# A change to a kernel

A Trainium2 kernel in Tile. Each change is traced through the code before it is run; then its result is given, and at the end why.

## The inputs

From the reference program:

~~~python
D_MODEL = 2048
BATCH = 1
SEQ = 256
DEPTH = 1
CTX_LEN = 256
GRID_W = 64
HEAD_DIM = D_MODEL // 16
N_HEADS_A = 8
N_KV_A = 2
GQA_GROUP = N_HEADS_A // N_KV_A
WINDOW = 128
BLOCK = 128
N_HEADS_B = 8
NB_ROWS = 8
NB_COLS = 16
D_FF = ((8 * D_MODEL // 3 + 255) // 256) * 256
CONV_W = 3
ROPE_BASE = 10000.0
EPS = 1e-6
NEG_INF = -1e30
W_QA = N_HEADS_A * HEAD_DIM
W_KA = N_KV_A * HEAD_DIM
W_B = N_HEADS_B * HEAD_DIM
SPLIT_WIDTHS = (W_QA, W_KA, W_KA, W_B, W_B, W_B, D_MODEL, D_MODEL)
SPLIT_POINTS = tuple(sum(SPLIT_WIDTHS[:i + 1]) for i in range(len(SPLIT_WIDTHS) - 1))
D_IN = sum(SPLIT_WIDTHS)
kernel_name = 'hybrid_dit_window_gqa_natten_convffn'
_drawn_inputs = setup_inputs
def setup_inputs(seed: int = 0) -> dict:
    key = jax.random.key(seed)
    ks = jax.random.split(key, 20)
    def nrm(k, shape, scale):
        return jax.random.normal(k, shape, jnp.float32) * scale
    def gain(k):
        return 1.0 + nrm(k, (DEPTH, D_MODEL), 0.05)
    return {
        'x': nrm(ks[0], (BATCH, SEQ, D_MODEL), 1.0),
        'c': nrm(ks[1], (BATCH, D_MODEL), 1.0),
        'ctx': nrm(ks[2], (BATCH, CTX_LEN, D_MODEL), 1.0),
        'c_ctx': nrm(ks[3], (D_MODEL,), 1.0),
        'w_mod': nrm(ks[4], (DEPTH, D_MODEL, 6 * D_MODEL), D_MODEL ** -0.5),
        'b_mod': nrm(ks[5], (DEPTH, 6 * D_MODEL), 0.01),
        'g_attn_pre': gain(ks[6]),
        'g_attn_post': gain(ks[7]),
        'g_ffn_pre': gain(ks[8]),
        'g_ffn_post': gain(ks[9]),
        'w_in': nrm(ks[10], (DEPTH, D_MODEL, D_IN), D_MODEL ** -0.5),
        'sink_a': nrm(ks[11], (DEPTH, N_HEADS_A), 1.0),
        'rpb_b': nrm(ks[12], (DEPTH, N_HEADS_B, 2 * NB_ROWS - 1, 2 * NB_COLS - 1), 0.5),
        'w_br_a': nrm(ks[13], (DEPTH, W_QA, D_MODEL), W_QA ** -0.5),
        'w_br_b': nrm(ks[14], (DEPTH, W_B, D_MODEL), W_B ** -0.5),
        'w_o': nrm(ks[15], (DEPTH, D_MODEL, D_MODEL), D_MODEL ** -0.5),
        'w_up': nrm(ks[16], (DEPTH, D_MODEL, 2 * D_FF), D_MODEL ** -0.5),
        'conv_w': nrm(ks[17], (DEPTH, CONV_W, 2 * D_FF), CONV_W ** -0.5),
        'conv_b': nrm(ks[18], (DEPTH, 2 * D_FF), 0.01),
        'w_down': nrm(ks[19], (DEPTH, D_FF, D_MODEL), D_FF ** -0.5),
    }
def setup_inputs(seed=0):
    import zlib
    import numpy as np
    out = dict(_drawn_inputs(seed))
    spreads = {}
    factors = {'b_mod': 2.933, 'sink_a': 8.0, 'conv_b': 8.0}
    for name, (base, spread) in spreads.items():
        noise = np.random.default_rng([zlib.crc32(name.encode()), seed]).standard_normal(out[name].shape)
        drawn = base * np.exp(spread * noise) if base else spread * noise
        out[name] = jnp.asarray(drawn.astype(out[name].dtype))
    for name, factor in factors.items():
        out[name] = (out[name] * factor).astype(out[name].dtype)
    return out
~~~

## The kernel

This version passes the check below. Parts that the changes do not touch are left out, as marked.

~~~python
from contextlib import ExitStack
import numpy as np
import concourse.bass as bass
import concourse.tile as tile
from concourse import mybir
from concourse._compat import with_exitstack
from concourse.masks import make_identity
F32 = mybir.dt.float32
F32R = mybir.dt.float32r
AF = mybir.ActivationFunctionType
ALU = mybir.AluOpType
P = 128
D = 2048
KT = D // P
# ... lines 15 to 21 left out
FT = DFF // P
NMOD = 96
EPS = 1e-6
NEG = -1e30
GRID = 64
NEAR = 416
SCALE = HD ** -0.5
C_BMOD = 0
C_GPRE1 = 96
C_GPOST1 = 112
C_GPRE2 = 128
C_GPOST2 = 144
C_CW = 160
C_CB = C_CW + 3 * 2 * FT
C_SINK = C_CB + 2 * FT
NCOL = C_SINK + NHA
B_V = 0
B_Q = 10
B_BR = B_Q + 16
B_WO = B_BR + 48
B_UP = B_WO + 16
B_DN = B_UP + 88
NBLK = B_DN + 44
NK1 = 6
NK2 = NKVA + NHB - NK1
ND = 8
NE = 6
SW = (KT - ND) * P // 4
# ... lines 50 to 56 stand in the diff
SEQ_O = "DSDSDSDD"
AHEAD = [(h, p) for h in range(2) for p in range(NS) if p not in OWN]
NSUM = len(AHEAD)
SUMS_UP = [3, *range(4, FT, 2), 37]
def direct_tile(j):
    return j if j < J0 else j - 2 * NS
def is_folded(j):
    return J0 <= j < J0 + 2 * NS
def kept(p):
    return p - sum(q < p for q in LATE)
def block_of_sum(n):
    h, p = AHEAD[n]
    return B_DN + h * len(SEQ) + [i for i, kind in enumerate(SEQ) if kind == "S"][p]
@with_exitstack
def layer_kernel(ctx, tc, xc, xt, ccol, crow, wm_sc, wm_sd, wm_sh, wm_b, cols, wk, wkt, ws, rope, mask_a, bias_b, out):
    nc = tc.nc
    sync = nc.sync
    cp = ctx.enter_context(tc.tile_pool(name="cp", bufs=1))
    wp = ctx.enter_context(tc.tile_pool(name="wp", bufs=2))
    up = ctx.enter_context(tc.tile_pool(name="up", bufs=2))
    ps = ctx.enter_context(tc.tile_pool(name="ps", bufs=1, space=bass.MemoryType.PSUM))
    def acc(name):
        return ps.tile([P, 512], F32, tag="a", bufs=6, name=name)
    def bank(name):
        return ps.tile([P, 512], F32, tag="b", bufs=2, name=name)
    col = cp.tile([P, NCOL], F32, name="col")
    ccs = ExitStack()
    cc = ccs.enter_context(tc.tile_pool(name="ccp", bufs=1, side="right")).tile([P, KT, 32], F32, name="cc")
# ... lines 85 to 104 left out
    nc.scalar.activation(cc[:, :, 0:2], c2, AF.Silu)
    x1d = tc.dram_tile([S, D], F32, name="x1d")
    sild = tc.dram_tile([2 * KT, P], F32, name="sild")
    ggd = tc.dram_tile([2, KT, P], F32, name="ggd")
    shd = tc.dram_tile([3, D], F32, name="shd")
    sumd = [tc.dram_tile([P, 2048], F32, name=f"sumd{n}") for n in range(NSUM)]
    nraw = [0]
    nmod = [0]
    def raw_block(src, shape=(P, 2048), parts=1):
        nraw[0] += 1
        r = wp.tile([P, 2048], F32, tag="raw", bufs=4, name=f"raw{nraw[0]}")
        n = int(np.prod(shape[1:]))
        v = r[:, :n]
        for q in range(0, n, n // parts):
            w = slice(q, q + n // parts) if parts > 1 else slice(None)
            sync.dma_start(out=v[:, w] if len(shape) == 2 else v.rearrange("p (a b) -> p a b", a=shape[1]), in_=src[:, w] if parts > 1 else src)
        return v
    def split(hi, lo, src, after=None):
        with ExitStack() as es:
            if after:
                es.enter_context(tc.issue_after(after[0]))
            a_ = nc.scalar.activation(hi, src, AF.Copy)
        with ExitStack() as es:
            if after:
                es.enter_context(tc.issue_after(after[1]))
            v_ = nc.vector.tensor_tensor(out=lo, in0=src, in1=hi, op=ALU.subtract)
        return a_.ins, v_.ins
    def halves(r, off, pool=None, after=None):
# ... lines 133 to 139 stand in the diff
        half(slice(0, n // 2), after)
        if after and after[2:]:
            after[2].append(lambda after: half(slice(n // 2, n), after))
        else:
            half(slice(n // 2, n), after)
        return h, lo
    srcs = [(wk[k, :, : NK1 * P], (P, NK1 * P)) for k in range(2)]
    srcs += [(wk[2 * g : 2 * g + 2, :, : NK1 * P].rearrange("k p n -> p k n"), (P, 2, NK1 * P)) for g in range(1, 8)]
    b0 = len(srcs)
    srcs += [(ws[i], (P, 2048)) for i in range(NBLK)]
    raws, parts, nblk, place, queue, last = {}, {q: None for q in range(b0)}, [b0], {}, {}, []
    sum_of = {b0 + block_of_sum(n): n for n in range(NSUM)}
    wsum, folding, before_high, sum_end = {}, [], [], []
    def load_to(i):
        for q in range(min(i, len(srcs) - 1) + 1):
            if q not in raws:
                if q in sum_of:
                    behind = SEQ[(q - b0 - B_DN - 1) % len(SEQ)] == "S"
                    if not behind:
                        wsum[q] = raw_block(sumd[sum_of[q]])
                    nraw[0] += 1
                    r = raws[q] = wp.tile([P, 2048], F32, tag="raw", bufs=4, name=f"raw{nraw[0]}")
                    for w in (slice(0, 512), slice(1024, 2048)):
                        sync.dma_start(out=r[:, w], in_=srcs[q][0][:, w])
                    if behind:
                        wsum[q] = raw_block(sumd[sum_of[q]])
                else:
                    raws[q] = raw_block(*srcs[q])
    def split_sum(q, half, after=None):
        w = slice(half * 1024, half * 1024 + 1024)
        t = [folding[0].tile([P, 1024], F32R, tag=f"t{half}{c}", bufs=1, name=f"t{half}{c}{q}") for c in "hl"]
        sum_end[:] = split(t[0][:], t[1][:], wsum[q][:, w], after)
# ... lines 172 to 178 stand in the diff
            with tc.issue_after(last[0]), tc.issue_after(last[1]):
                s_ = before_high[0]() if before_high else None
                for half in range(2):
                    split_sum(q, half, s_ and (last[0], s_))
                after = s_ and before_high[1]()
        for w in (slice(0, 512), slice(1024, 2048)):
            split(h[:, w], lo[:, w], raws[q][:, w], after)
        if q not in sum_of:
            wsum[q] = raws[q]
            for half in range(2):
                weight_sums(raws[q], half)
                if SEQ[(q - b0 - B_DN - 1) % len(SEQ)] == "D":
                    split_sum(q, half)
    def weight_sums(r, part):
        q = [r[:, n * 512 : n * 512 + 512] for n in range(4)]
        if part == 0:
            nc.vector.tensor_tensor(out=r[:, :1024], in0=r[:, :1024], in1=r[:, 512:1536], op=ALU.subtract)
            return
        nc.vector.tensor_tensor(out=q[2], in0=q[0], in1=q[2], op=ALU.add)
# ... lines 198 to 210 stand in the diff
    def act_sums(t, e, a):
        e0, e1 = e[:, :P], e[:, P:]
        t_ = [t[:, i * P : i * P + P] for i in range(4)]
        for o, x, y, op in (
            (t_[2], e0, e1, ALU.subtract), (t_[0], e1, a[:, P:], ALU.add), (t_[1], t_[0], e0, ALU.subtract),
            (t_[3], a[:, :P], t_[1], ALU.subtract)):
            v_ = nc.vector.tensor_tensor(out=o, in0=x, in1=y, op=op)
        total[:] = [t[:]]
        return v_.ins
    total = []
    tosum, nsum = [], [0]
    def load_sum():
        if nsum[0] + len(tosum) < NSUM:
            tosum.append(raw_block(ws[block_of_sum(nsum[0] + len(tosum))]))
    def sum_part(i):
        if not tosum:
            return
        weight_sums(tosum[0], i)
        if i:
            nc.gpsimd.dma_start(out=sumd[nsum[0]], in_=tosum.pop(0))
            nsum[0] += 1
    def split_to(i):
        load_to(i)
        for q in range(min(i, len(srcs) - 1) + 1):
            if q not in parts:
                d = q - b0 - B_WO
                if 0 <= d < len(SEQ_O) and SEQ_O[d] == "S":
                    folded_o(q)
                    continue
                d = q - b0 - B_DN
                if d >= 0 and SEQ[d % len(SEQ)] == "S":
                    folded(q)
                else:
                    parts[q] = halves(raws[q], 8 if q - b0 < B_Q else 0, place.get(q), queue.get(q))
# ... lines 245 to 249 left out
        return parts[i]
    def mm2(pt, wh, wl, act, k0, n, kk0, first, last, step=P, off=0):
        for i in range(n):
            a = act[:, kk0 + i]
            w = slice((k0 + i) * step + off, (k0 + i) * step + off + P)
            nc.tensor.matmul(pt[:, :], wh[:, w], a, start=first and i == 0, stop=False, skip_group_check=True)
            nc.tensor.matmul(pt[:, :S], wl[:, w], a[:, 0], start=False, stop=last and i == n - 1, skip_group_check=True)
    def add_halves(out_, pt, nm):
        t = up.tile([P, S], F32, tag="half", bufs=2, name=f"half_{nm}")
        a_ = nc.scalar.activation(t[:], pt[:, S:], AF.Copy)
        v_ = nc.vector.tensor_tensor(out=out_, in0=pt[:, :S], in1=t[:], op=ALU.add)
        return a_.ins, v_.ins
    def rstd_of(pt, dst):
        nc.scalar.activation(dst, pt, AF.Sqrt, scale=1.0 / D, bias=eps[:, 0:1])
        return nc.vector.reciprocal(dst, dst).ins
    held, mod_end = [], [48]
    def load_mod():
        if nmod[0] + len(held) < mod_end[0]:
            held.append(raw_block(wm_b[nmod[0] + len(held)]))
    def mods(n, row, ahead=1):
        for _ in range(min(n, mod_end[0] - nmod[0])):
            if not held:
                load_mod()
            r = held.pop(0)
            j = nmod[0]
            nmod[0] += 1
            if ahead:
                load_mod()
# ... lines 278 to 289 stand in the diff
        return g
    def gain_dram(i, g):
        pt = bank(f"ptg{i}")
        nc.tensor.transpose(pt[:KT, :P], g, ident[:])
        e = up.tile([P, P], F32, tag="half", bufs=2, name=f"ge{i}")
        nc.scalar.activation(e[:KT, :], pt[:KT, :P], AF.Copy)
        sync.dma_start(out=ggd[i], in_=e[:KT, :])
    def gain_row(i, dst):
        sync.dma_start(out=dst, in_=ggd[i].rearrange("a b -> (a b)").partition_broadcast(P))
    def keep_busy(n, nm, pt=None):
        pt = bank(f"busy_{nm}") if pt is None else pt
        for _ in range(n):
            p_ = nc.tensor.matmul(pt[:, :P], ident[:], ident[:], start=True, stop=True)
        return p_.ins
    zs = ExitStack()
    with ExitStack() as mx:
        hp = mx.enter_context(tc.tile_pool(name="hp", bufs=1))
        hh = hp.tile([P, 2, KT, 2, S], F32R, name="h")
        hx, hc = hh[:, 0], hh[:, 1]
        room = hc.rearrange("p k a s -> p (k a s)")
        ap = mx.enter_context(tc.tile_pool(name="ap", bufs=1))
        kT = ap.tile([P, NKVA + NHB, T2], F32, name="kT")
        with ExitStack() as at:
            ones = kT[:, 0, :P]
            nc.gpsimd.memset(ones, 1.0)
            def of(v, t):
                t = t.rearrange("p (g s) -> p g s", s=P)
                return t[:, 1:3] if v else t[:, 0:4:3]
# ... lines 318 to 382 left out
            def scale_of(k, n, ev):
# ... lines 384 to 393 left out
                for t in range(k, k + n):
                    for v in range(2):
# ... lines 396 to 404 left out
                        if k:
                            v_ = nc.vector.scalar_tensor_tensor(
                                out=h_[:, 1], in0=x_, scalar=g_, in1=h_[:, 0], op0=ALU.mult, op1=ALU.subtract)
                return a_.ins, v_.ins
            def first_low(after):
                for v in range(2):
                    with tc.issue_after(after):
                        v_ = nc.vector.scalar_tensor_tensor(
                            out=hh[:, v, 0, 1], in0=xn[:, 0, v * S : v * S + S], scalar=Gc[:, 0, v : v + 1], in1=hh[:, v, 0, 0],
                            op0=ALU.mult, op1=ALU.subtract)
                queue[0, 4 * P] = (done[0], v_.ins)
            sq_ = []
            def squares(k, after, behind=None):
                sq = sp.tile([P, 2, T2], F32, tag="sq", bufs=2, name=f"sq{k}")
                with tc.issue_after(after):
                    sq_[:] = [nc.scalar.activation(sq[:], xn[:, k : k + 2], AF.Square).ins]
                if k:
                    with ExitStack() as es:
                        if behind:
                            es.enter_context(tc.issue_after(behind))
                        nc.vector.tensor_tensor(out=sq[:, 0], in0=sq[:, 0], in1=sq[:, 1], op=ALU.add)
                    return nc.vector.tensor_tensor(out=ssq[:], in0=ssq[:], in1=sq[:, 0], op=ALU.add).ins
                return nc.vector.tensor_tensor(out=ssq[:], in0=sq[:, 0], in1=sq[:, 1], op=ALU.add).ins
            ru = {}
            def load_unit(u):
                if u < KT + KT // 2:
                    ru[u] = sp.tile([P, 2, T2], F32, tag="sq", bufs=2, name=f"ru{u}").rearrange("p a b -> p (a b)")
                    k = 2 * (u - KT)
                    sync.dma_start(
                        out=ru[u].rearrange("p (a b) -> p a b", a=2),
                        in_=wk[k : k + 2, :, NK1 * P :].rearrange("k p n -> p k n"))
            done_u = {}
            def unit(u):
                if u < KT:
                    n, raw = NK1 * P, raws[u if u < 2 else 1 + u // 2]
# ... lines 440 to 446 stand in the diff
                        first_low(done_u[u][1])
                    done_u[u] = split(
                        h[:, q : q + step], h[:, n + q : n + q + step], raw[:, o + q : o + q + step], queue.get((u, q), queue.get(u)))
                return h[:, :n], h[:, n : 2 * n]
            shrow, rsd, ndot = [], {}, [0]
            junk = kT[:, NK1:].rearrange("p a b -> p (a b)")
            def load_sd(t):
                if t < NE:
                    rsd[t] = sp.tile([P, D], F32, tag="sd", bufs=2, name=f"sd{t}")
                    sync.dma_start(out=rsd[t], in_=wm_sd[t])
            def dot(after=None):
                t, v = divmod(ndot[0], 2)
                ndot[0] += 1
                with ExitStack() as es:
                    if after:
                        es.enter_context(tc.issue_after(after))
                    d_ = nc.vector.scalar_tensor_tensor(
                        out=rsd[t][:] if v else junk, in0=rsd[t][:], scalar=1.0, in1=shrow[v], op0=ALU.mult, op1=ALU.mult,
                        accum_out=sh0[:, t, v : v + 1]).ins
                if v:
                    nc.vector.tensor_scalar(
                        out=shc[:, :2, t], in0=sh0[:, t], scalar1=col[:, C_BMOD + t : C_BMOD + t + 1], scalar2=None, op0=ALU.add)
                    if t:
                        load_sd(t + 2)
                return d_
            def keys(pk, wh, wl, o, k, part=slice(0, 3)):
                w = slice(o, o + P)
                for a, wt in ((0, wh), (0, wl), (1, wh))[part]:
                    nc.tensor.matmul(
                        pk[:], wt[:, w], hh[:, :, k, a], start=k == 0 and a == 0 and wt is wh,
# ... lines 477 to 484 left out
            for k in range(KT):
# ... lines 486 to 494 left out
                if k == 2:
                    cr = sp.tile([P, D], F32, tag="sd", bufs=2, name="cr")[: 2 * KT, :P]
# ... lines 497 to 500 left out
                if k in (6, 8):
                    shrow.append(silu_row(wp, "wl", 2, (k - 6) // 2, F32R))
# ... lines 503 to 508 left out
                if k == 12:
                    loads.close()
# ... lines 511 to 565 left out
            for k in range(KT):
# ... lines 567 to 580 left out
                if k == KT - 2:
                    split_to(b0)
                    load_to(b0 + 1)
# ... lines 584 to 610 left out
            order.close()
            for k in range(3, KT - ND + NE):
# ... lines 613 to 616 left out
                if k == 9:
                    split_to(b0 + 1)
# ... lines 619 to 621 left out
            st.close()
            ccs.close()
            vp = at.enter_context(tc.tile_pool(name="vp", bufs=1, side="right"))
            vv = vp.tile([P, 4, 1280], F32, name="vv")
            rowp = mx.enter_context(tc.tile_pool(name="rowp", bufs=1))
# ... lines 627 to 630 left out
            crb = [silu_row(rowp, "row")]
            crow_c = silu_row(cbp, "row", v=1)
            junk = cbp.tile([P, D], F32, name="junk")
            rsl, shr = {}, {}
            def late_dots(n):
                for i in range(n, n + 2):
# ... lines 637 to 639 left out
                    nc.vector.scalar_tensor_tensor(
                        out=rsl[t] if v else junk[:], in0=rsl[t], scalar=1.0, in1=crow_c[:] if v else crb[0][:],
# ... lines 642 to 652 left out
            def shift_rows():
# ... lines 654 to 659 left out
                for v in range(2):
                    shr[v] = cbp.tile([P, D], F32, tag=("row", "row1")[v], bufs=1, name=f"shr{v}")
# ... lines 662 to 671 left out
            def beside(n, keys, ahead=1):
                for _ in range(n):
# ... lines 674 to 688 left out
                    else:
                        mods(1, crb[0][:], ahead)
            nb = 0
            for c, (n0, nw, per) in enumerate(((0, 512, 4), (512, 512, 4), (1024, 256, 8))):
                pv = [acc(f"pv{c}_{i}") for i in range(4)]
                for g in range(KT // per):
                    wh, wl = block(2)
                    for kk in range(per):
# ... lines 697 to 708 left out
                        for i in range(4):
                            src, t0 = (hx, hc, hc, hx)[i], i // 2 * P
                            for q, (a, wt) in enumerate(((0, wh), (1, wh), (0, wl))):
# ... lines 712 to 718 left out
            kv.close()
# ... lines 720 to 729 left out
            def gate_done(j, i):
                def f(pg):
                    g = gq.tile([P, S], F32, tag=f"g{i}", name=f"g{j}_{i}")
                    add_halves(g[:], pg, f"g{j}_{i}")
# ... lines 734 to 760 left out
            def fill(half):
# ... lines 762 to 766 left out
                if cur:
                    (wh, wl), pq, done = cur
                    mm2(pq, wh, wl, hx, 8 * half, 8, 8 * half, half == 0, half == 1)
# ... lines 770 to 790 left out
            def scores(hd):
# ... lines 792 to 799 left out
                for qt in range(2):
                    w = slice(0, T2) if is_a else slice(T2 - NEAR, T2) if qt else slice(0, NEAR)
                    s_ps = acc(f"s{hd}_{qt}")[:, w]
# ... lines 803 to 819 left out
            def transposes(hd):
                pT = pTs[hd] = room[:, 7 * T2 : 11 * T2].rearrange("p (b a s) -> p b a s", b=4, a=2)
                for qt in range(2):
                    pt = bank(f"pt{hd}_{qt}")
                    for b in range(4):
                        nc.tensor.transpose(pt[:, b * P : b * P + P], sms[hd, qt][:, b * P : b * P + P], ident[:])
                    cs = slice(qt * P, qt * P + P)
                    split(pT[:, :, 0, cs], pT[:, :, 1, cs], pt[:].rearrange("p (b q) -> p b q", b=4))
# ... lines 828 to 844 left out
            for p in range(NH + 1):
# ... lines 846 to 861 left out
                if p in (1, 4, 7, 10):
                    with tc.issue_after(last[1]):
                        mods(1, crb[0][:])
# ... lines 865 to 868 left out
        gp = br.enter_context(tc.tile_pool(name="gp", bufs=2, side="right"))
        crb = crb[0]
        oab = hc
        def gate(j, i):
            wh, wl = block()
            pg = acc(f"pg{j}_{i}")
            mm2(pg, wh, wl, hx, 0, KT, 0, True, True)
            mods(1, crb[:])
            gate_done(j, i)(pg)
            nc.scalar.activation(sgs[j, i][:], sgs[j, i][:], AF.Sigmoid)
        for j in range(KT):
# ... lines 880 to 891 left out
            wh, wl = block()
            if j == 8:
                gr = gain_cols(0, 0, C_GPOST1, gp)
            if j == 9:
                gain_dram(0, gr)
            for i in range(2):
                pb = acc(f"pb{j}_{i}")
                mm2(pb, wh, wl, oab, i * 8, 8, i * 8, True, True)
                t = gp.tile([P, S], F32, tag="bt", name=f"bt{j}_{i}")
                add_halves(t[:], pb, f"b{j}_{i}")
# ... lines 902 to 909 left out
            if j in (1, 4, 6, 8, 10, 12):
                mods(1, crb[:])
        br.close()
    final = []
    def norm_gain(act, nk, yg, grow, ss, nm, lead, done, extra=None, more=None):
        cs2 = [slice(c * 512, c * 512 + 512) for c in range(2)]
        C = {(t, 0): acc(f"o0_{t}") for t in range(2)}
        X = {1: bank("xo1"), 6: bank("xo6"), 5: acc("xo5"), 7: acc("xo7")}
        C.update({(t, 1): acc(f"o1_{t}") for t in range(2)})
        begun = set()
        def product(key, a, wh, wl, w, stop):
            pt = C[key] if key in C else X[key]
            for q, (i, wt) in enumerate(((0, wh), (1, wh), (0, wl))):
# ... lines 923 to 925 left out
        def fold(wts, p, fz):
            (wh, wl), (ta, tb) = wts
# ... lines 928 to 931 left out
            product(1, A(0), wh, wl, sl[2], end)
            product((0, 0), A(1), wh, wl, sl[3], False)
            product((0, 1), A(6), wh, wl, sl[0], False)
# ... lines 935 to 938 left out
        def add(out_, a, b):
            nc.vector.tensor_tensor(out=out_, in0=a, in1=b, op=ALU.add)
        def folded_sums():
            y = lambda t, c: yg[:, t, cs2[c]]
# ... lines 943 to 947 left out
        def close_2(c):
            for t in range(2):
                y = yg[:, t, cs2[c]]
                add(y, C[t, c][:], y)
            for t in range(2):
                y = yg[:, t, cs2[c]]
# ... lines 954 to 957 left out
        late, d, p = [], 0, 0
        for n, kind in enumerate(SEQ_O):
            if SEQ_O[n + 1 : n + 2] == "S":
                fz = yp.tile([P, 2, 4, P], F32R, tag="fz", bufs=2, name=f"fz{n}")
                split(*(fz[:, q].rearrange("p i t -> p (i t)") for q in range(2)), zsum[:, p])
            wts = block(3)
            if late:
                late.pop(0)()
            if kind == "S":
                fold(wts, p, fz)
                p += 1
                if p == len(PO):
                    late = [folded_sums, lambda: close_2(0), lambda: close_2(1)]
# ... lines 971 to 979 left out
        for c in range(2, 4):
            py = [acc(f"py_{nm}{c}_{t}") for t in range(2)]
            cs = slice(c * 512, c * 512 + 512)
            def part(wts, g, t):
                wh, wl = wts
                for kk in range(4):
                    k = 4 * g + kk
                    w = slice(kk * 512, kk * 512 + 512)
                    for q, (a, wt) in enumerate(((0, wh), (1, wh), (0, wl))):
# ... lines 989 to 992 left out
            def close(t, after=None):
                with ExitStack() as es:
                    if after:
                        es.enter_context(tc.issue_after(after))
                    nc.scalar.activation(yg[:, t, cs], py[t][:], AF.Square, accum_out=ss[:, t, c : c + 1])
                nc.vector.tensor_tensor(out=yg[:, t, cs], in0=py[t][:], in1=grow[:, cs], op=ALU.mult)
                if more:
                    more(c, t, cs)
            n = nk // 4
            for g in range(n if c < 3 else n - lead):
                wts = block(3)
                if late:
                    late.pop(0)()
# ... lines 1006 to 1010 left out
            if c < 3:
                for t in range(2):
                    close(t)
            else:
# ... lines 1015 to 1018 left out
                for t in range(2):
# ... lines 1020 to 1022 left out
                    close(t, after)
                    after = done(t)
        return after
    def rstd_tok(ss, r):
        nc.vector.tensor_reduce(out=r, in_=ss[:, :3], axis=mybir.AxisListType.X, op=ALU.add)
        nc.vector.tensor_scalar(out=r, in0=r, scalar1=1.0 / D, scalar2=EPS, op0=ALU.mult, op1=ALU.add)
        a_ = nc.scalar.activation(r, ss[:, 3:4], AF.Sqrt, scale=1.0 / D, bias=r)
# ... lines 1030 to 1034 left out
    with ExitStack() as ys:
        yp = ys.enter_context(tc.tile_pool(name="yp", bufs=1))
        x1 = yp.tile([P, 2, D], F32, name="x1")
# ... lines 1038 to 1052 left out
        yg = yp.tile([P, 2, D], F32, name="yg")
        grow = yp.tile([P, D], F32, name="grow")
        ss = yp.tile([P, 2, 4], F32, name="ss")
        sq = yp.tile([P, 2, 3, 4], F32, name="sq")
        r = yp.tile([P, 2, 2], F32, name="r")
        m = yp.tile([P, 2, 8], F32, name="m")
        yp.tile([P, 64], F32, name="rim3")
        junk = yp.tile([P, 2, 512], F32, name="junk2")
        gain_row(0, grow)
        place[b0 + B_UP - 1] = yp
        pu, dg, last_sum = [], {}, []
        def squared(t, cs, c):
            nc.scalar.activation(junk[:, 0], x1[:, t, cs], AF.Square, accum_out=sq[:, t, 2, c : c + 1])
        def sums(c, t, cs):
            last_sum[:] = [
                nc.scalar.activation(junk[:, 0], yg[:, t, cs], AF.Square, accum_out=sq[:, t, 0, c : c + 1]).ins]
            nc.vector.scalar_tensor_tensor(
                out=junk[:, 1], in0=yg[:, t, cs], scalar=2.0, in1=x1[:, t, cs], op0=ALU.mult, op1=ALU.mult,
# ... lines 1071 to 1073 left out
            if c == 2:
                nc.vector.tensor_reduce(out=m[:, t, 4:5], in_=sq[:, t, 2], axis=mybir.AxisListType.X, op=ALU.add)
                nc.vector.tensor_scalar(out=m[:, t, 5:6], in0=m[:, t, 4:5], scalar1=-1.0, scalar2=None, op0=ALU.mult)
                nc.vector.tensor_scalar(out=m[:, t, 6:7], in0=m[:, t, 4:5], scalar1=1.0 / D, scalar2=EPS, op0=ALU.mult, op1=ALU.add)
        def residual_part(t, a, b):
            cs = slice(a, b)
            return nc.vector.scalar_tensor_tensor(
                out=x1[:, t, cs], in0=yg[:, t, cs], scalar=r[:, 0, t : t + 1], in1=x1[:, t, cs],
                op0=ALU.mult, op1=ALU.add).ins
        def scaled(t, c0, c1, act=False):
            cs, r_ = slice(c0 * P, c1 * P), r[:, 1, t : t + 1]
            if act:
                return nc.scalar.activation(yg[:, t, cs], x1[:, t, cs], AF.Copy, scale=r_).ins
            return nc.vector.tensor_scalar(out=yg[:, t, cs], in0=x1[:, t, cs], scalar1=r_, scalar2=None, op0=ALU.mult).ins
        def residual(t):
            r1, r2, v = r[:, 0, t : t + 1], r[:, 1, t : t + 1], m[:, t, 2:3]
            rstd_tok(ss[:, t], r1)
            for n in range(t, 2 * t + 1):
                dg[n] = yp.tile([P, P], F32, name=f"dg{n}")
# ... lines 1093 to 1102 left out
            a_ = nc.scalar.activation(r2, v, AF.Sqrt, scale=1.0 / D, bias=m[:, t, 6:7])
# ... lines 1104 to 1118 left out
        p_, *behind = norm_gain(zz, KT, yg, grow, ss, "o", 2, residual, beside, sums)
        zs.close()
        group = [(0,), (1, 2), (3, 4), (5, 6), (7,)] + [(j, j + 1) for j in range(8, KT, 2)]
        ptx = {}
        def turn(b, ts, js=None):
            if b not in ptx:
                ptx[b] = (acc if b % 2 else bank)(f"ptx{b}")
            for t in ts:
                for f, j in enumerate(group[b]):
# ... lines 1128 to 1132 left out
                    else:
                        nc.tensor.transpose(d, yg[:, t, j * P : j * P + P], ident[:])
# ... lines 1135 to 1140 left out
        def split_tiles(b):
            low = []
            for f, j in enumerate(group[b]):
# ... lines 1144 to 1146 left out
                hi, lo = (h2[:, j, q].rearrange("p (r c) -> p r c", c=GRID) for q in range(2))
# ... lines 1148 to 1150 left out
                low.append((j, g_, s_, px, t_, hi, lo))
            for j, g_, s_, px, t_, hi, lo in low:
                if j in (3, 7, 8, 9, 11, 15):
                    v_ = nc.vector.tensor_tensor(out=lo, in0=t_, in1=hi, op=ALU.subtract)
                else:
                    nc.vector.tensor_scalar(out=t_, in0=hi, scalar1=s_, scalar2=None, op0=ALU.subtract)
                    v_ = nc.vector.scalar_tensor_tensor(out=lo, in0=px, scalar=g_, in1=t_, op0=ALU.mult, op1=ALU.subtract)
            return a_.ins, v_.ins
        def first_pairs(k, part=0):
            for i in range(4):
                w = slice(k % 4 * 512 + i * P, k % 4 * 512 + i * P + P)
                if part == 0:
                    mm2(pu[i], wh, wl, h2, k % 4, 1, k, False, k == KT - 1, step=512, off=i * P)
                elif part == 1:
                    for q, wt in enumerate((wh, wl)):
                        nc.tensor.matmul(pu[i][:, :S], wt[:, w], h2[:, k, 0], start=q == 0, stop=False, skip_group_check=True)
                else:
                    nc.tensor.matmul(pu[i][:, S:], wh[:, w], h2[:, k, 1], start=False, stop=False, skip_group_check=True)
        wh, wl = parts[nblk[0]]
        with tc.issue_after(p_), tc.manual_schedule(engines={mybir.EngineType.PE}):
            for b in range(4):
                turn(b, (0,))
            nc.tensor.matmul(pu[3][:], dg[2][:], yg[:, 1, 1536:], start=False, stop=True)
# ... lines 1174 to 1195 left out
            for k in range(2, KT):
                if k % 4 == 0:
                    wh, wl = parts[nblk[0]]
# ... lines 1199 to 1218 left out
    cv = hs.enter_context(tc.tile_pool(name="cv", bufs=2))
    mod_end[0] = 64
    fs = fp.tile([P, NS - len(LATE), 2, 7, P], F32R, name="fs")
    late_a = fp.tile([P, len(LATE), 2, S], F32, name="late_a")
    late_f = fp.tile([P, 2, 7, P], F32R, name="late_f")
    ff = fp.tile([P, FT - 2 * NS, 2, S], F32R, name="ff")
    crb = ff[:, FT - 2 * NS - 4 :].rearrange("p k a s -> p (k a s)").bitcast(F32)
    sync.dma_start(out=crb, in_=sild[0:KT].rearrange("a b -> (a b)").partition_broadcast(P))
# ... lines 1227 to 1238 left out
    def gate(j, a, g):
        nc.scalar.activation(g[:], g[:], AF.Silu)
        p, odd = divmod(j - J0, 2)
        o = late_a[:, LATE.index(p), odd] if is_folded(j) and p in LATE else a[:]
# ... lines 1243 to 1246 left out
        elif p not in LATE:
# ... lines 1248 to 1253 left out
    def act_split(dst, a, part):
        hi, lo = (dst[:, q].rearrange("p i t -> p (i t)") for q in range(2))
        o, w = ((0, P), (P, 2 * P), (3 * P, 4 * P))[part]
        return split(hi[:, o : o + w], lo[:, o : o + w], total[0] if part == 2 else a[:, :w])
# ... lines 1258 to 1260 left out
    late, p, aa = [lambda: early(0), lambda: late.append(lambda: early(1))], None, {}
    for j in range(2, FT + 1):
        for i in range(2):
            now, late = late, []
            if p is not None:
                j_, i_ = (j, 0) if i else (j - 1, 1)
                f = j_ + i_ * FT
                u, queue[nblk[0] + 1] = evac(p, f)
                def rest(u=u, f=f, j=j_, i=i_):
                    aa[j, i] = conv(u, f, i)
                    if i:
                        late.append(lambda: gate(j, aa.pop((j, 0)), aa.pop((j, 1))))
                now.append(rest)
            if j < FT:
                wh, wl = block(3)
            with tc.issue_after(last[0]), tc.issue_after(last[1]):
                for fn in now:
                    fn()
                if j in SUMS_UP:
                    sum_part(i)
                elif i and j > 4:
                    mods(1, crb, 0)
                if i:
                    (load_sum if j + 1 in SUMS_UP else load_mod if j > 3 else list)()
                if (j, i) == (40, 0):
                    gr = gain_cols(1, 48, C_GPOST2, cv)
            if j == 43 and i == 0:
                gain_dram(1, gr)
            if j < FT:
                p = acc(f"pu{j}_{i}")
                mm2(p, wh, wl, h2, 0, KT, 0, True, True)
            else:
                p = None
    hs.close()
# ... lines 1295 to 1300 stand in the diff
        third = slice(1024, 1536)
        if t:
            o = bank("o")
            nc.tensor.matmul(o[:], ident[:], x1[:, t, third], start=True, stop=False)
        _, v_ = rstd_tok(ss[:, t], r[:, t : t + 1])
        if t:
            dg = up.tile([P, S], F32, tag="half", bufs=2, name="dg3")[:, :P]
            nc.scalar.activation(dg, ident[:], AF.Copy, scale=r[:, t : t + 1])
            nc.tensor.matmul(o[:], dg, yg[:, t, third], start=False, stop=True)
            nc.scalar.activation(yg[:, t, third], o[:], AF.Copy)
            nc.scalar.dma_start(out=out[:, t, third], in_=yg[:, t, third])
        for c in (0, 1, 3) if t else range(4):
            cs = slice(c * 512, c * 512 + 512)
            nc.vector.scalar_tensor_tensor(
                out=yg[:, t, cs], in0=yg[:, t, cs], scalar=r[:, t : t + 1], in1=x1[:, t, cs],
                op0=ALU.mult, op1=ALU.add)
            (sync if t or c % 2 else nc.scalar).dma_start(out=out[:, t, cs], in_=yg[:, t, cs])
    first_wts = block(3)
    yg = yp.tile([P, 2, D], F32, name="yg2")
    late, rows = [], {}
    def row_of(h):
        rows[h] = yp.tile([P, 1024], F32, tag="grow2", bufs=1, name=f"grow2_{h}")
        sync.dma_start(out=rows[h], in_=ggd[1, 8 * h : 8 * h + 8].rearrange("a b -> (a b)").partition_broadcast(P))
    row_of(0)
    down = [j for j in range(FT) if not is_folded(j)]
    entries = [(j, c) for c in range(2) for j in down]
    ndir = len(entries) // 4
    for h in range(2):
        c0, c1 = 2 * h, 2 * h + 1
        cs = [slice(c * 512, c * 512 + 512) for c in (c0, c1)]
        C = {(t, 0): acc(f"c{c0}_{t}") for t in range(2)}
        X = {1: bank(f"x{h}1"), 6: bank(f"x{h}6"), 5: acc(f"x{h}5"), 7: acc(f"x{h}7")}
        C.update({(t, 1): acc(f"c{c1}_{t}") for t in range(2)})
        begun = set()
        def product(pt, a, wh, wl, w, k, stop=False):
            for q, (i, wt) in enumerate(((0, wh), (1, wh), (0, wl))):
# ... lines 1337 to 1339 left out
        def direct(wts, d, t):
            for kk in range(4):
                n, c = entries[4 * d + kk]
                j = direct_tile(n)
                product(
                    C[t, c], lambda i: ff[:, j, i, t * P : t * P + P], *wts, slice(kk * 512, kk * 512 + 512), (t, c),
                    stop=n == down[-1])
        def fold(wts, p, behind=None):
            (wh, wl), (ta, tb) = wts
            sl = [slice(i * 512, i * 512 + 512) for i in range(4)]
            f_ = late_f if p in LATE else fs[:, kept(p)]
            A = lambda n: lambda i: f_[:, i, n]
            end = p == NS - 1
            def plain():
                product(X[1], A(0), wh, wl, sl[2], 1, end)
                product(C[0, 0], A(1), wh, wl, sl[3], (0, 0))
                product(C[0, 1], A(6), wh, wl, sl[0], (0, 1))
# ... lines 1357 to 1363 left out
            product(C[1, 0], A(2), *tb, sl[1], (1, 0))
# ... lines 1365 to 1368 left out
        def late_pair(p):
            return [late_a[:, LATE.index(p), q] for q in range(2)]
        def late_sums(p):
            e, o = late_pair(p)
            return act_sums(yp.tile([P, 512], F32, tag="asum", bufs=1, name=f"asum{h}_{p}"), e, o)
        def late_split(p):
            e, o = late_pair(p)
            after, *_ = [act_split(late_f, a, part) for part, a in ((2, None), (1, o), (0, e))]
            return after
        before_high[:] = [lambda: late_sums(f) if f in LATE else None, lambda: late_split(f)]
        def add(out_, a, b):
            nc.vector.tensor_tensor(out=out_, in0=a, in1=b, op=ALU.add)
        def close(t, c, part, after=None, junk=None):
            y = yg[:, t, cs[c]]
            if part == 1:
                add(y, C[t, c][:], y)
            with ExitStack() as es:
                if after:
                    es.enter_context(tc.issue_after(after))
                nc.scalar.activation(
                    (junk or C[t, c])[:] if part else y, y if part else C[t, c][:], AF.Square,
                    accum_out=ss[:, t, c0 + c : c0 + c + 1])
            if part < 2:
                nc.vector.tensor_tensor(
                    out=y, in0=y if part else C[t, c][:], in1=rows[h][:, c * 512 : c * 512 + 512], op=ALU.mult)
        def sums_1():
            nc.scalar.activation(yg[:, 0, cs[0]], X[1][:], AF.Copy)
            add(yg[:, 1, cs[1]], X[6][:], yg[:, 0, cs[0]])
            add(yg[:, 1, cs[0]], X[7][:], yg[:, 1, cs[1]])
        def sums_2():
            add(yg[:, 0, cs[1]], X[5][:], yg[:, 1, cs[1]])
            add(yg[:, 1, cs[1]], X[5][:], yg[:, 1, cs[0]])
        d, f, lead = 0, 0, 2 * h
        for n, kind in enumerate(SEQ[: len(SEQ) - lead]):
            q = nblk[0] - (h == n == 0)
            nxt = q + 1 if SEQ[(n + 1) % len(SEQ)] == "S" else None
            wts = first_wts if h == n == 0 else block(2 if kind == "S" else 3)
            if late:
                late.pop(0)()
            if kind == "S":
                fold(wts, f, nxt)
                load_to(q + 3)
                f += 1
                if f == NS:
                    late = [sums_1, sums_2, lambda: close(0, 0, 1), lambda: close(1, 0, 1)]
                    if h:
                        row_of(h)
                        sync.dma_start(out=x1, in_=x1d.rearrange("(a p) d -> p a d", p=P))
                        late[1:] = [lambda: (sums_2(), add(C[1, 1][:], C[1, 1][:], yg[:, 1, cs[1]]))]
            else:
                for t in range(2):
                    direct(wts, d, t)
                d += 1
            if h and n == 4:
                warm_table(AF.Sqrt, "d", ss[:, 0, 0:1])
        if h == 0:
            for t in range(2):
                add(yg[:, t, cs[1]], C[t, 1][:], yg[:, t, cs[1]])
            for t in range(2):
                close(t, 1, 2, junk=X[5 + 2 * t])
            def scaled(cs=cs):
                for t in range(2):
                    nc.vector.tensor_tensor(out=yg[:, t, cs[1]], in0=yg[:, t, cs[1]], in1=rows[0][:, 512:], op=ALU.mult)
            late = [lambda: None, scaled]
        else:
            wts, after = [], None
            for g in range(ndir - lead, ndir):
                wts.append(block(3))
                direct(wts[-1], g, 0)
                close(g - ndir + lead, 0, 1)
            for t in range(2):
                if t:
                    for i, g in enumerate(range(ndir - lead, ndir)):
                        direct(wts[i], g, 1)
                close(t, 1, 1 - t, after)
                after = finish(t)
BY_COL = np.arange(S).reshape(S // GRID, GRID).T.reshape(-1)
def keyed(m):
    m = m[..., BY_COL, :][..., BY_COL]
    m = np.concatenate([m[..., :P], np.zeros_like(m), m[..., P:]], axis=-1)
# ... lines 1449 to 1473 left out
def _layout(x, c, ctx, c_ctx, w_mod, b_mod, g_attn_pre, g_attn_post, g_ffn_pre, g_ffn_post,
# ... lines 1475 to 1489 left out
    o["xt"] = x.reshape(2, P, D).transpose(1, 0, 2)
    o["ccol"] = np.stack([cols_of(f(c)[0]), cols_of(f(c_ctx))], axis=2)
    o["crow"] = np.concatenate([f(c)[0].reshape(KT, P), f(c_ctx).reshape(KT, P)])
    o["wm_sd"] = np.concatenate([w_mod[:, : NE * P], w_mod[:, D - (ND - NE) * P : D]], axis=1).T.reshape(ND, P, D)
    o["wm_sh"] = w_mod[:, NE * P : D - (ND - NE) * P].reshape(KT, P, 4 * SW)
    o["wm_sc"] = units(w_mod[:, 2048:4096]).reshape(KT, P, D)
    o["wm_b"] = w_mod[:, 4096:].T.reshape(64, P, D)
# ... lines 1497 to 1503 left out
    qa, ka = (a.reshape(D, -1, HD)[:, :, perm].reshape(D, -1) for a in (qa, ka))
    flat = lambda a: a.reshape(-1, P, 2048)
    o["wk"] = np.concatenate([kb, ka], axis=1).reshape(KT, P, KW)
    o["wkt"] = np.concatenate([kb, ka], axis=1).T.reshape(NKVA + NHB, P, D)
# ... lines 1508 to 1524 left out
    wo = f(w_o)[0].reshape(KT, P, D)
    ws[B_WO:B_UP] = slabs(f(w_o)[0], 512)
    entries, n = [(j, c) for c in range(2) for j in KO], 0
    for i, kind in enumerate(SEQ_O):
        if kind == "D":
# ... lines 1530 to 1536 left out
    ws[B_UP : B_UP + 4] = slabs(first, 512)
    u = flat(units(wu))
    ws[B_UP + 4 : B_DN : 2] = u[2:FT]
    ws[B_UP + 5 : B_DN : 2] = u[FT + 2 :]
    wd = f(w_down)[0].reshape(FT, P, D)
    down = [j for j in range(FT) if not is_folded(j)]
    entries = [(j, c) for c in range(2) for j in down]
    for h in range(2):
        n, g = iter(range(0, len(entries), 4)), iter(range(NS))
        for i, kind in enumerate(SEQ):
            if kind == "D":
                m = next(n)
                ws[B_DN + h * len(SEQ) + i] = np.concatenate(
                    [wd[j][:, h * 1024 + c * 512 : h * 1024 + c * 512 + 512] for j, c in entries[m : m + 4]], axis=1)
            else:
                j = J0 + 2 * next(g)
                a, b = (wd[k][:, h * 1024 : h * 1024 + 1024].reshape(P, 2, 512) for k in (j, j + 1))
                ws[B_DN + h * len(SEQ) + i] = np.concatenate([b[:, 1], a[:, 1], a[:, 0], b[:, 0]], axis=1)
# ... lines 1555 to 1560 left out
def kernel(**inputs):
# ... lines 1562 to 1568 left out
    for name in _INS:
        a = laid[name]
        arrays[f"in_{name}_dram"] = a
        args.append(nc.dram_tensor(f"in_{name}_dram", a.shape, _mybir.dt.from_np(a.dtype), kind="ExternalInput").ap())
    args.append(nc.dram_tensor("out_0_dram", (P, 2, D), _mybir.dt.from_np(np.dtype("float32")), kind="ExternalOutput").ap())
# ... lines 1574 to 1577 left out
    return np.ascontiguousarray(got.transpose(1, 0, 2).reshape(1, S, D))
~~~

## The check

Each version is built for the chip and then run in the instruction-level simulator with its race detector on. The run must end, and the outputs must be finite and agree with the reference within bounds. A version can fail by a data race, a semaphore race, a deadlock, NaN or inf, wrong values, a read of memory that it has not written, or a refusal by the build. The simulator fills memory that was never written with NaN and refuses most reads of bytes that still belong to an earlier tile. Tile gives a tile its slot at its first write; tiles of one tag take their slots in the order in which the code first writes them, while other ready work may be reordered; a deadlock over slots is found when the kernel is built. The race detector takes semaphore waits and drains, with what follows from them, as order. Queue order serves between TensorE's matmuls and transposes, except in the row-tile case below; on another engine it does not order a compute instruction's write after an earlier compute instruction's read, whatever the distance. It also counts as data races, when nothing orders them, two engines on one PSUM bank and 32-partition quadrant, reads included; two matmuls from different row tiles of one tiling mode into one bank and quadrant; and two Pool instructions in which different Q7 cores both read or both write the same 16 partitions, the cores being counted from each operand's start partition. A wait on an engine's compute instruction covers its earlier compute instructions. Most reads of SBUF or PSUM bytes last written under another tensor's name are refused, padding included.

## Change 1, to the kernel above

~~~diff
--- before.py
+++ after.py
@@ -50,7 +50,7 @@
 KW = (NKVA + NHB) * P
 J0, NS = 14, 13
 SEQ = "DSSDSSSDSSSDSSSDSSDDDD"
-LATE = (2, 5, 8, 11)
+LATE = (0, 2, 5, 8, 11)
 OWN = (12,)
 PO = (2, 4, 6)
 KO = [j for j in range(KT) if j // 2 * 2 not in PO]
@@ -133,7 +133,7 @@
         n = r.shape[-1]
         b = 1 if pool else 2
         h, lo = (
-            (pool or wp).tile([P, 2064], F32R, tag=f"w{q}", bufs=b, name=f"w{q}{nraw[0]}")[:, off : off + 2048]
+            (pool or wp).tile([P, 2048 + 128], F32R, tag=f"w{q}", bufs=b, name=f"w{q}{nraw[0]}")[:, off : off + 2048]
             for q in "hl")
         def half(q, after):
             last[:] = split(h[:, q], lo[:, q], r[:, q], after)
@@ -172,7 +172,7 @@
         parts[q][1].append(t)
     def folded(q):
         h, lo = (
-            wp.tile([P, 2064], F32R, tag=f"w{c}", bufs=2, name=f"w{c}{q}")[:, :2048] for c in "hl")
+            wp.tile([P, 2048 + 128], F32R, tag=f"w{c}", bufs=2, name=f"w{c}{q}")[:, :2048] for c in "hl")
         parts[q] = (h, lo), []
         after = tuple(sum_end) if SEQ[(q - b0 - B_DN - 1) % len(SEQ)] == "S" else None
         if q in sum_of and SEQ[(q - b0 - B_DN - 1) % len(SEQ)] == "D":
@@ -198,13 +198,13 @@
         nc.vector.tensor_tensor(out=q[3], in0=q[3], in1=q[2], op=ALU.subtract)
     def folded_o(q):
         r = raws[q]
-        h, lo = (wp.tile([P, 2064], F32R, tag=f"w{c}", bufs=2, name=f"w{c}{q}")[:, :2048] for c in "hl")
+        h, lo = (wp.tile([P, 2048 + 128], F32R, tag=f"w{c}", bufs=2, name=f"w{c}{q}")[:, :2048] for c in "hl")
         for w in (slice(0, 512), slice(1024, 2048)):
             split(h[:, w], lo[:, w], r[:, w])
         ts = []
         for i, c in enumerate("hl"):
             weight_sums(r, i)
-            t = place[b0 + B_UP - 1].tile([P, 2064], F32R, tag=f"w{c}", bufs=1, name=f"t{c}{q}")
+            t = place[b0 + B_UP - 1].tile([P, 2048 + 128], F32R, tag=f"w{c}", bufs=1, name=f"t{c}{q}")
             ts.append((t[:, :1024], t[:, 1024:2048]))
             queue[q + 1] = split(*ts[i], r[:, i * 1024 : i * 1024 + 1024])
         parts[q] = (h, lo), ts
@@ -278,12 +278,12 @@
             nc.vector.scalar_tensor_tensor(
                 out=r, in0=r, scalar=1.0, in1=row, op0=ALU.mult, op1=ALU.mult, accum_out=modx[:, j : j + 1])
     def silu_row(pool, tag="crb", bufs=1, v=0, like=F32):
-        r = pool.tile([P, D + (0 if like == F32 else 16)], like, tag=tag, bufs=bufs, name=f"crb{v}_{nmod[0]}")
+        r = pool.tile([P, D + (0 if like == F32 else 128)], like, tag=tag, bufs=bufs, name=f"crb{v}_{nmod[0]}")
         r = r if like == F32 else r[:, :D].bitcast(F32)
         sync.dma_start(out=r, in_=sild[v * KT : v * KT + KT].rearrange("a b -> (a b)").partition_broadcast(P))
         return r
     def gain_cols(i, j0, g0, pool):
-        g = pool.tile([P, KT], F32, tag="gr", bufs=1, name=f"gr{i}")
+        g = pool.tile([P, 120], F32, tag="gr", bufs=1, name=f"gr{i}")[:, :KT]
         nc.vector.tensor_tensor(
             out=g, in0=modx[:, j0 : j0 + KT], in1=col[:, C_BMOD + 32 + j0 : C_BMOD + 32 + j0 + KT], op=ALU.add)
         nc.vector.tensor_tensor(out=g, in0=g, in1=col[:, g0 : g0 + KT], op=ALU.mult)
@@ -440,7 +440,7 @@
                     o = u % 2 * n if u > 1 else 0
                 else:
                     n, raw, o = 2 * NK2 * P, ru.pop(u), 0
-                h = wp.tile([P, 2064], F32R, tag="wh", bufs=2, name=f"ku{u}")[:, 8:]
+                h = wp.tile([P, 2048 + 128], F32R, tag="wh", bufs=2, name=f"ku{u}")[:, 8:]
                 step = 2 * P if u < 2 else n
                 for q in range(0, n, step):
                     if u == 0 and q == 2 * step:
@@ -1295,6 +1295,7 @@
     yp = ctx.enter_context(tc.tile_pool(name="yp2", bufs=1))
     ss = yp.tile([P, 2, 4], F32, name="ss_2")
     r = yp.tile([P, 2], F32, name="r_2")
+    yp.tile([P, 100], F32, name="rim2")
     folding.append(yp)
     x1 = fs[:].rearrange("p k a i t -> p (k a i t)")[:, : 2 * D].bitcast(F32).rearrange("p (a d) -> p a d", a=2)
     def finish(t):
~~~

### Trace

1. The hunks in order.
 - `LATE` gains pair 0. This alters `fs`, `late_a`, `kept`, `late_f`, `gate`, `before_high` and `fold`.
 - `halves`, `folded`, `folded_o` and the key units: `wh`/`wl` tiles grow from 2064 to 2176 columns. `folded_o`'s tiles in pool `yp` grow likewise.
 - `silu_row`: the F32R form becomes D + 128 columns.
 - `gain_cols`: tag `gr` becomes 120 columns wide, and `[:, :KT]` is used.
 - Pool `yp2` gains an unused `rim2` tile of 100 columns.

2. Widths. 2048 + 128 = 2176. In `halves`, `off` is 8 or 0, so columns 8 to 2055 are inside. The key unit takes `[:, 8:]`, which leaves 2168 columns; it uses `h[:, :n]` and `h[:, n : 2 * n]`, and n is at most `2 * NK2 * P` = 1024 (`NK2` = 2 + 8 - 6 = 4), or 768 for early units, so 2048 is the most. `silu_row` asks for 2048 + 128 = 2176 under `wl`, the same width as the others. It then slices `:D` before the bitcast. No read leaves written columns.

3. `gr`. `g` is now the slice `[:, :KT]`. `gain_cols` writes all 16 columns in its first `tensor_tensor`, and `gain_dram` transposes those same 16 into `pt[:KT, :P]`. Columns 16 to 119 are never read. `rim2` has no printed write or read, so no slot content can matter.

4. Space. Per partition, `wh`/`wl` grow by 448 bytes times four slots, 1792 bytes, and 896 bytes more in `yp`. `gr` grows by 416 bytes and `rim2` may take 400. Against this, `fs` goes from 9 to 8 entries of 2·7·128·4 = 7168 bytes, and `late_a` from 4 to 5 entries of 2048 bytes: 5120 bytes less in the FFN part. Several pool declarations are left out, so no total can be formed. Nothing printed points to an overflow.

5. Does `x1` still fit over `fs`? `x1` needs 2·D = 4096 columns and `fs` now has 8·2·7·128 = 14336. It covers entries 0 to 2 (1792 columns each). The reload of `x1` comes after the last fold of h = 1, since it sits under `f == NS`. The overlay holds.

6. Index of pairs. `kept(p)` is p minus the late pairs below p: p = 1 gives 0, p = 3 gives 1, p = 4 gives 2, p = 12 gives 12 - 5 = 7. That is the last of 8 entries. `LATE.index` gives 0 to 4 for `late_a`'s 5 entries. All are in bounds.

7. Who writes pair 0's activations? In `gate`, `o = late_a[:, LATE.index(p), odd]` sends j = 14 and 15 to `late_a` entry 0. The `elif p not in LATE` branch now skips the early splitting into `fs`. So the seven operands of pair 0 must come from `late_split(0)` into `late_f`, reached only through `before_high`.

8. The place of `before_high`. `folded(q)` enters it only if q is in `sum_of` and the previous kind is D. In `SEQ` the S positions are 1, 2, 4, 5, 6, 8, 9, 10, 12, 13, 14, 16, 17. Pairs 2, 5, 8, 11 sit at 4, 8, 12, 16, each after a D; pair 0 sits at 1, after the D at 0. It is of the right kind, and (0, 0) and (1, 0) are in `AHEAD`. What remains is when `folded` runs for it.

9. When does `block` split? Its body is left out, so the printed uses must tell. `queue[nblk[0] + 1] = evac(p, f)` stands immediately before `wh, wl = block(3)`, giving ordering for block `nblk[0] + 1`. `wh, wl = parts[nblk[0]]` reads a split block that has not been taken yet. `split_to(b0)` and `split_to(b0 + 1)` both come before the value loop's `block(2)`. `fold(wts, f, nxt)` is handed q + 1, and `split_sum` does `parts[q][1].append(t)`, which needs `folded(q + 1)` to have made that entry. All fit a `block` that splits one block ahead of the one it returns.

10. Run the start of the down product under that reading. `folding.append(yp)` runs, then `first_wts = block(3)` returns the D block at n = 0 and splits n = 1, pair 0. That is consistent with `folding[0]` having to exist before this call. In `folded` the line is `s_ = before_high[0]() if before_high else None`. At this point `before_high` is the empty list from `wsum, folding, before_high, sum_end = {}, [], [], []`; its only printed fill, `before_high[:] = [...]`, is inside `for h in range(2)`, later. So `s_` is None, and `after = s_ and before_high[1]()` is None too. The guard for an empty list has a use only for this call.

11. Does a later call repair it? `split_to` skips any q already in `parts`, so when n = 1 is reached pair 0 is not folded again. `late_sums(0)` and `late_split(0)` do not run for h = 0. Middle trip: at n = 3, f is 2, the block for n = 4 is split with `before_high` filled, and `late_f` is written for pair 2. For h = 1, n = 0 finds the list filled and f = 0, so pair 0 would be written there. Only the first half misses it.

12. The read. At h = 0, n = 1, `fold(wts, 0, nxt)` picks `f_ = late_f if p in LATE`, and `product(X[1], A(0), ...)` reads `late_f[:, 0, 0]`. The first printed write to `late_f` is pair 2's, later in program order. The matmul therefore reads bytes never written under that name. The old code read `fs[:, kept(0)]` here, filled during the up phase.

13. Other places. With `s_` None, `split_sum(q, half, s_ and ...)` and the `raws` splits merely get no extra order. For h = 1 `late_f` is rewritten after pair 11's reads; Tile tracks such reuse and writes the waits. In the down product, `total` is used only where `late_sums` ran.

14. Weighing. The width and pad changes close. Pair 0 was made late, yet its block is split with `first_wts`, before the hooks that fill `late_f` exist. The omitted body of `block` leaves some doubt. The forecast is a read of unwritten `late_f` at the first fold, met before any NaN reaches an output.

Verdict before the run: it reads memory that it has not written, or goes out of bounds (chance of passing: 10 in 100).

### Result

The version read memory that it had not written, or went out of bounds.

~~~text
RuntimeError: Attempt to read data for sbuf tensor late_f_7482 (id: 713) accessed memory that's potentially conflicting with
  - junk_1531 (line 633, id: 129)
~~~

## Trying a fix

Steps 10 to 12 found this: the refused `late_f_7482` read is pair 0's fold at h = 0, over bytes left by `junk_1531`. The repair must fill `before_high` before `first_wts`, with `f` and `h` at 0, so pair 0 stays late.

~~~diff
--- before.py
+++ after.py
@@ -1317,4 +1317,15 @@
                 op0=ALU.mult, op1=ALU.add)
             (sync if t or c % 2 else nc.scalar).dma_start(out=out[:, t, cs], in_=yg[:, t, cs])
+    h = f = 0
+    def late_pair(p):
+        return [late_a[:, LATE.index(p), q] for q in range(2)]
+    def late_sums(p):
+        e, o = late_pair(p)
+        return act_sums(yp.tile([P, 512], F32, tag="asum", bufs=1, name=f"asum{h}_{p}"), e, o)
+    def late_split(p):
+        e, o = late_pair(p)
+        after, *_ = [act_split(late_f, a, part) for part, a in ((2, None), (1, o), (0, e))]
+        return after
+    before_high[:] = [lambda: late_sums(f) if f in LATE else None, lambda: late_split(f)]
     first_wts = block(3)
     yg = yp.tile([P, 2, D], F32, name="yg2")
@@ -1368,14 +1379,4 @@
             if p not in OWN:
                 plain()
-        def late_pair(p):
-            return [late_a[:, LATE.index(p), q] for q in range(2)]
-        def late_sums(p):
-            e, o = late_pair(p)
-            return act_sums(yp.tile([P, 512], F32, tag="asum", bufs=1, name=f"asum{h}_{p}"), e, o)
-        def late_split(p):
-            e, o = late_pair(p)
-            after, *_ = [act_split(late_f, a, part) for part, a in ((2, None), (1, o), (0, e))]
-            return after
-        before_high[:] = [lambda: late_sums(f) if f in LATE else None, lambda: late_split(f)]
         def add(out_, a, b):
             nc.vector.tensor_tensor(out=out_, in0=a, in1=b, op=ALU.add)
~~~

With the hooks set and `f` = 0, `first_wts` sums pair 0 from `late_a` and splits all seven operands into `late_f` before its fold; pair 2 rewrites it later under Tile's waits. `asum` keeps its tag and size, so `yp2` needs no more space, though its first write moves ahead of `yg2`. The left-out part of `gate` and a second fault from the widened tiles remain the risks; a pass is likelier than not. Chance of passing: 77 in 100.

The patched version passed the check.

The pass confirms that filling `before_high` ahead of `first_wts` cures the fault for the check; the patched version was not run on a chip. Pair 0 stays late and the wider tiles stay, so no part of the change is given up. The order that the data needs is added: sums and split of pair 0 before its fold. With `s_` set, `folded` also queues the splits of that block's `raws` behind the first of `late_split`'s splits, as it does for the other late pairs. The first write of `asum` moves ahead of that of `grow2`, in `row_of(0)`; it already stood ahead of the first printed write of `yg2`, in `sums_1`, so only the `tile()` call of `yg2` is passed. The body of `block` is left out, but the patch only moves the fill, and of the printed lines between the two places only `block(3)` can lead to `folded`, so the pass bears out that `first_wts` splits pair 0.

## Why change 1 failed

The rule comes from the check: most reads of SBUF or PSUM bytes last written under another tensor's name are refused. In the passing kernel pair 0 was outside `LATE` and read `fs[:, kept(p)]`, so an empty `before_high` during `first_wts` did no harm.

A chip would be harmed: by the code, nothing puts pair 0's activations into `late_f` before its fold at h = 0, so the matmuls there would use leftover bytes and give wrong output (not run).

The trace in hindsight. Steps 10 and 11 decided it, and step 12 names the tile that the message reports and the fold that reads it.

Step 9 inferred from its uses that `block`, whose body is left out, splits one block ahead; the refused read and the pass of the patched version support this. Step 13's "`total` is used only where `late_sums` ran" is said of the down product; whether `gate` uses `total` too rests on left-out lines. The `product(X[1], A(0), ...)` of step 12 stands in `plain`, and the fix's diff shows `plain()` called for pairs outside `OWN` at the end of `fold`, after the product with `A(2)`; the refused read was therefore probably an earlier one of the same fold. The space question of step 4 is settled: the program was built and ran.

To carry over. When an item joins a list that moves its preparation into a hook, check that the hook is already installed when that item's preparation runs, above all for the first item, which may be prefetched before the loop that installs the hook.
